# A change to a kernel

A Trainium2 kernel in raw Bass. Each change is traced through the code before it is run; then its result is given, and at the end why.

## The inputs

From the reference program:

~~~python
D_MODEL = 2048
BATCH = 1
SEQ = 256
DEPTH = 2
N_A = (DEPTH + 1) // 2
N_B = DEPTH - N_A
D_RNN = D_MODEL
LRU_BLOCK = 256
N_BLK = D_RNN // LRU_BLOCK
CONV_W = 4
LRU_C = 8.0
N_HEADS = D_MODEL // 128
NOPE_D = 128
ROPE_D = 64
QK_D = NOPE_D + ROPE_D
V_D = 128
Q_LORA = 512
KV_LORA = 512
ROPE_THETA = 10000.0
Q_BLOCK = 128
D_FF = ((8 * D_MODEL // 3 + 255) // 256) * 256
NORM_EPS = 1e-6
kernel_name = "yoco_rglru_mla_hybrid"
_drawn_inputs = setup_inputs
def setup_inputs(seed: int = 0) -> dict:
    key = jax.random.key(seed)
    ks = jax.random.split(key, 32)
    f32 = jnp.float32
    def w(k, shape, fan_in):
        return jax.random.normal(k, shape, f32) * (fan_in ** -0.5)
    def gain(k, shape):
        return 1.0 + 0.02 * jax.random.normal(k, shape, f32)
    def bias(k, shape):
        return 0.02 * jax.random.normal(k, shape, f32)
    x = jax.random.normal(ks[0], (BATCH, SEQ, D_MODEL), f32)
    offset = jax.random.randint(ks[1], (BATCH, 1), 0, 1024, dtype=jnp.int32)
    positions = offset + jnp.arange(SEQ, dtype=jnp.int32)[None, :]
    u = jax.random.uniform(ks[2], (N_A, D_RNN), f32, minval=0.9, maxval=0.999)
    a0 = u ** (1.0 / LRU_C)
    lru_lambda = jnp.log(a0) - jnp.log1p(-a0)
    return {
        "x": x,
        "positions": positions,
        "norm_mix": gain(ks[3], (DEPTH, D_MODEL)),
        "norm_ffn": gain(ks[4], (DEPTH, D_MODEL)),
        "lru_w_in": w(ks[5], (N_A, D_MODEL, 2 * D_RNN), D_MODEL),
        "lru_b_in": bias(ks[6], (N_A, 2 * D_RNN)),
        "lru_conv_w": w(ks[7], (N_A, CONV_W, D_RNN), CONV_W),
        "lru_conv_b": bias(ks[8], (N_A, D_RNN)),
        "lru_w_gate": w(ks[9], (N_A, N_BLK, LRU_BLOCK, 2 * LRU_BLOCK), LRU_BLOCK),
        "lru_b_gate": bias(ks[10], (N_A, N_BLK, 2 * LRU_BLOCK)),
        "lru_lambda": lru_lambda,
        "lru_w_out": w(ks[11], (N_A, D_RNN, D_MODEL), D_RNN),
        "lru_b_out": bias(ks[12], (N_A, D_MODEL)),
        "kv_norm_in": gain(ks[13], (D_MODEL,)),
        "w_dkv": w(ks[14], (D_MODEL, KV_LORA + ROPE_D), D_MODEL),
        "kv_latent_norm": gain(ks[15], (KV_LORA,)),
        "w_ukv": w(ks[16], (KV_LORA, N_HEADS, NOPE_D + V_D), KV_LORA),
        "k_norm": gain(ks[17], (QK_D,)),
        "w_dq": w(ks[18], (N_B, D_MODEL, Q_LORA), D_MODEL),
        "q_latent_norm": gain(ks[19], (N_B, Q_LORA)),
        "w_uq": w(ks[20], (N_B, Q_LORA, N_HEADS, QK_D), Q_LORA),
        "q_norm": gain(ks[21], (N_B, QK_D)),
        "w_o": w(ks[22], (N_B, N_HEADS * V_D, D_MODEL), N_HEADS * V_D),
        "ffn_w_in": w(ks[23], (DEPTH, D_MODEL, 2 * D_FF), D_MODEL),
        "ffn_w_out": w(ks[24], (DEPTH, D_FF, D_MODEL), D_FF),
    }
def setup_inputs(seed=0):
    import zlib
    import numpy as np
    out = dict(_drawn_inputs(seed))
    spreads = {}
    factors = {'norm_mix': 4.633,
     'norm_ffn': 2.833,
     'lru_b_gate': 8.0,
     'kv_norm_in': 8.0,
     'kv_latent_norm': 8.0,
     'k_norm': 8.0,
     'q_latent_norm': 8.0,
     'q_norm': 8.0,
     'lru_b_out': 2.974}
    for name, (base, spread) in spreads.items():
        noise = np.random.default_rng([zlib.crc32(name.encode()), seed]).standard_normal(out[name].shape)
        drawn = base * np.exp(spread * noise) if base else spread * noise
        out[name] = __import__('jax').numpy.asarray(drawn.astype(out[name].dtype))
    for name, factor in factors.items():
        out[name] = (out[name] * factor).astype(out[name].dtype)
    return out
~~~

## The kernel

This version passes the check below. Parts that the changes do not touch are left out, as marked.

~~~python
from contextlib import ExitStack
import numpy as np
import concourse.bass as bass
from concourse import mybir
F32 = mybir.dt.float32
F32R = mybir.dt.float32r
I32 = mybir.dt.int32
ALU = mybir.AluOpType
ACT = mybir.ActivationFunctionType
AX = mybir.AxisListType
P = 128
SEQ = 256
NT = SEQ // P
D = 2048
KT = D // P
FF = 5632
W = 512
KC = 4
FB = FF // W
NB = D // W
HEADS, NOPE, ROPE, QK, VD = 16, 128, 64, 192, 128
PAIRS = HEADS // 2
KV_LORA = Q_LORA = 512
DKV = KV_LORA + ROPE
HALF = DKV // 2
LT = KV_LORA // P
EPS = 1e-6
SCALE = 1.0 / float(np.sqrt(QK))
NEG = -1e30
C_REC = 0
C_GATE = C_REC + 16
C_GEL = C_GATE + 4
C_LOUT = C_GEL + 16
C_UP0 = C_LOUT + 16
C_DOWN0 = C_UP0 + 8 * FB
C_DKV = C_DOWN0 + 4 * FB
C_DQ = C_DKV + 8
C_PAIR = C_DQ + 4
C_WO = C_PAIR + 2 * PAIRS
C_UP1 = C_WO + 16
C_DOWN1 = C_UP1 + 8 * FB
CHUNKS = C_DOWN1 + 4 * FB
DOWN_C = (C_LOUT, C_DOWN0, C_WO, C_DOWN1)
DOWN_G = (4, FB, 4, FB)
# ... lines 45 to 48 left out
ROWS_A = 90
B_IN, CONV_W, CONV_B = 0, 32, 96
ROWS_B = 112
B_GATE, LAM = 0, 32
ROWS_C = 48
def act_slot(g):
    return 4 * g if g < 2 else 8 + 4 * (g % 2)
TWO_PI = (6.28125, float(np.floor((2 * np.pi - 6.28125) * 2 ** 20) / 2 ** 20))
TWO_PI += (float(2 * np.pi - sum(TWO_PI)),)
PI_DOWN = 3.1415925
def build_program(nc, a, out):
    x, positions = a["x"], a["positions"]
    ctx = ExitStack()
    with ctx:
        def sb(name, shape, dt=F32, stack=ctx):
            return stack.enter_context(nc.sbuf_tensor(name, shape, dt))
        def sem(name):
            return ctx.enter_context(nc.semaphore(name))
        h = sb("h", [P, NT, D])
        act_hi = sb("act_hi", [P, KT, SEQ], F32R)
        act_lo = sb("act_lo", [P, KT, SEQ], F32R)
        raw = sb("raw", [P, 4, KC, W])
        w_hi = sb("w_hi", [P, 4, KC, W], F32R)
        w_lo = sb("w_lo", [P, 4, KC, W], F32R)
        gtmp = sb("gtmp", [P, NT, W])
        utmp = sb("utmp", [P, 4, 260])
        ident = sb("ident", [P, P])
        mask = sb("mask", [P, 3 * P])
        cols = sb("cols", [P, 3, P])
# ... lines 78 to 82 left out
        with nc.sbuf_tensor("feat", [P, 4 * FB, SEQ], F32) as feat:
# ... lines 84 to 104 left out
            bout = sb("bout", [P, D], F32, over)
            rows = sb("rows", [P, 3, P], F32, over)
# ... lines 107 to 109 left out
            ang = sb("ang", [P, 8, NT, 32], F32, over)
            posf = sb("posf", [P, NT], F32, over)
            sp = sb("sp", [P, 6, KT], F32, over)
        feat = sb("feat_all", [P, 4 * FB, SEQ])
        flat = feat[:, :, :].rearrange("p a b -> p (a b)")
        xn = flat[:, 0:NT * D].rearrange("p (t d) -> p t d", t=NT)
        ckr = flat[:, 0:NT * DKV].rearrange("p (t d) -> p t d", t=NT)
# ... lines 117 to 121 left out
        ps = [ctx.enter_context(nc.psum_tensor(f"bank{i}", [P, W], F32)) for i in range(8)]
        SS_X, SS_D, SS_T, RS = 0, 2, 10, 12
        SS_C, RS_C, SS_Q, RS_Q, SS_KR = 20, 22, 24, 26, 28
        SS_K, RS_K, SS_QH, RS_QH = 30, 34, 38, 42
        MX, NMX, PSUMS, RPS = 46, 50, 54, 58
        SS_KR4, QK_EPS4, INV_QK4, WAIT_SLOT, POOL_SLOT = 64, 68, 72, 76, 77
        x_in = [sem(f"x_in{t}") for t in range(NT)]
        vec_in = sem("vec_in")
        rope_in = sem("rope_in")
        bout_in = sem("bout_in")
        raw_in = [sem(f"raw_in{s}") for s in range(4)]
        w_hi_done = sem("w_hi_done")
        w_lo_done = sem("w_lo_done")
        chunk_used = sem("chunk_used")
        consts = sem("consts")
        cols_mm = sem("cols_mm")
        cols_done = sem("cols_done")
        prep = sem("prep")
        rope_done = sem("rope_done")
        x_sq = sem("x_sq")
        x_rstd = sem("x_rstd")
        xn_done = sem("xn_done")
        xT_mm = sem("xT_mm")
        bout_added = sem("bout_added")
        rstd_done = sem("rstd_done")
        ms_done = sem("ms_done")
        act_hi_done = sem("act_hi_done")
        act_lo_done = sem("act_lo_done")
# ... lines 150 to 217 left out
        def vector_loads():
            yield rows[0:16, 0, :], a["norm_mix"][0].rearrange("(r c) -> r c", c=P)
            yield rows[16:32, 0, :], a["norm_ffn"][0].rearrange("(r c) -> r c", c=P)
            yield rows[32:48, 0, :], a["kv_norm_in"].rearrange("(r c) -> r c", c=P)
            yield rows[48:64, 0, :], a["norm_mix"][1].rearrange("(r c) -> r c", c=P)
            yield rows[64:80, 0, :], a["norm_ffn"][1].rearrange("(r c) -> r c", c=P)
            yield rows[80:84, 0, :], a["kv_latent_norm"].rearrange("(r c) -> r c", c=P)
            yield rows[84:88, 0, :], a["q_latent_norm"][0].rearrange("(r c) -> r c", c=P)
            yield rows[88:89, 0, :], a["k_norm"][0:NOPE].rearrange("(r c) -> r c", c=P)
            yield rows[89:90, 0, :], a["q_norm"][0, 0:NOPE].rearrange("(r c) -> r c", c=P)
            yield rows[0:32, 1, :], a["lru_b_in"][0].rearrange("(r c) -> r c", c=P)
            yield rows[32:96, 1, :], a["lru_conv_w"][0].rearrange("w (r c) -> (w r) c", c=P)
            yield rows[96:112, 1, :], a["lru_conv_b"][0].rearrange("(r c) -> r c", c=P)
            yield rows[0:32, 2, :], a["lru_b_gate"][0].rearrange("n (r c) -> (n r) c", c=P)
            yield rows[32:48, 2, :], a["lru_lambda"][0].rearrange("(r c) -> r c", c=P)
        def rope_loads():
            yield posi[:, :], positions[0].rearrange("(t p) -> p t", p=P)
            yield invf[:, :], a["inv_freq"][0:1, :].broadcast_to([P, 32])
            yield rope_g[:, 0, :], a["k_norm"][NOPE:QK].rearrange("(o d) -> o d", o=1).broadcast_to([P, ROPE])
            yield rope_g[:, 1, :], a["q_norm"][0:1, NOPE:QK].broadcast_to([P, ROPE])
        vec_loads, rope_in_loads = list(vector_loads()), list(rope_loads())
        VEC_ALL, ROPE_ALL = 16 * len(vec_loads), 16 * len(rope_in_loads)
        @block.sync
        def _(sp_):
            for t in range(NT):
                sp_.dma_start(h[:, t, :], x[0, t * P:(t + 1) * P, :]).then_inc(x_in[t], 16)
            def load(m, s, src, dst=None):
                if not (isinstance(m, int) and m == 0):
                    sp_.wait_ge(w_lo_done, 4 * m + s - 3)
                sp_.dma_start(raw[:, s, :, :] if dst is None else dst, src).then_inc(raw_in[s], 16)
            def tile_rows(w, r, c, width=W):
                return w[r:r + KC * P, :].rearrange("(k p) n -> p k n", p=P)[:, :, bass.ds(c, width)]
            w_in = a["lru_w_in"][0]
            for dst, src in vec_loads[:6]:
                sp_.dma_start(dst, src, allow_slow_non_contiguous=True).then_inc(vec_in, 16)
            for s in range(4):
                if s == 1:
                    sp_.wait_ge(vec_in, VEC_ALL)
                load(0, s, tile_rows(w_in, s * KC * P, D))
            with sp_.Fori(1, NB) as j:
                for s in range(4):
                    load(j + C_REC // 4, s, tile_rows(w_in, s * KC * P, j * W + D))
            gate_rows = a["lru_w_gate"][0].rearrange("n d e -> (n d) e")
# ... lines 261 to 265 left out
            def down(w, c0, groups):
                by_group = w.rearrange("(g k p) n -> p g k n", k=KC, p=P)
                with sp_.Fori(0, groups) as g:
                    for b in range(NB):
                        src = by_group[:, bass.ds(g, 1), :, b * W:(b + 1) * W]
                        load(g + c0 // 4, b, src.rearrange("p g k n -> p (g k) n"))
            def up(w, c0):
                with sp_.Fori(0, FB) as i:
                    for c in range(8):
                        col = i * W + (c // 4) * FF
                        load(2 * i + (c0 // 4 + c // 4), c % 4, tile_rows(w, (c % 4) * KC * P, col))
# ... lines 277 to 301 left out
        def col(row_tile, c):
            return cols[:, row_tile, c:c + 1]
        def stat(c, n=1):
            return stats[:, c:c + n]
        gain = {"x": G_MIX0, 0: G_FFN0, 1: G_KV, "mix": G_MIX1, 2: G_FFN1}
        def hT_psum(b, q):
            return ps[2 * b + q // 2][:, (q % 2) * SEQ:(q % 2 + 1) * SEQ]
        def lru_bank(idx, q):
            return ps[4 * (idx % 2) + q][:, 0:SEQ]
        def latent_psum(i, q):
            return ps[6 - 2 * i + q // 2][:, (q % 2) * SEQ:(q % 2 + 1) * SEQ]
        def kv_psum(t):
            return ps[t][:, :].rearrange("p (e d) -> p e d", e=2)
        def q_psum(t):
            return ps[2 + t][:, 0:2 * QK].rearrange("p (e d) -> p e d", e=2)
        def seen(t):
            return slice(0, P) if t == 0 else slice(P, 3 * P)
        def score_psum(e, t):
            return ps[4 + e][:, seen(t)]
        def prob(e, t):
            return probs[:, e, seen(t)]
        def mask_of(t):
            return mask[:, 0:P] if t == 0 else mask[:, P:3 * P]
        def gate_block_done(eng, n):
            if n % 2:
                eng.wait_ge(chunk_used, C_GATE + n // 2 + 1)
            else:
                eng.wait_ge(gate_half, n // 2 + 1)
# ... lines 330 to 338 left out
        def chunk_size(n):
            return 2 * DKV if C_DKV <= n < C_DQ else KC * W
        def flat_chunk(buf, s, size):
            return buf[:, s, :, :].rearrange("p k n -> p (k n)")[:, 0:size]
        @block.scalar
        def _(act):
            A = nc.scalar
            def split(m, s):
                if isinstance(m, int) and 4 * m + s >= CHUNKS:
                    return
                size = chunk_size(4 * m + s) if isinstance(m, int) else KC * W
                act.wait_ge(raw_in[s], 16 * m + 16)
                if not (isinstance(m, int) and m == 0):
                    act.wait_ge(chunk_used, 4 * m + s - 3)
                A.activation(flat_chunk(w_hi, s, size), flat_chunk(raw, s, size), ACT.Copy).then_inc(w_hi_done, 1)
            def act_tiles(kind, b):
                if kind != "x":
                    act.wait_ge(hT_mm, kind * NB + b + 1)
                for q in range(4):
                    k = 4 * b + q
                    if kind == "x" and q % 2 == 0:
                        act.wait_ge(xT_mm, k // 2 + 1)
                    A.activation(act_hi[:, k, :], hT_psum(b, q), ACT.Copy,
                                 scale=col(0, gain[kind] + k)).then_inc(act_hi_done, 1)
                    if kind == 1 and q % 2:
                        A.activation(feat[:, k - 1:k + 1, :].rearrange("p a b -> p (a b)"), ps[2 * b + q // 2][:, :],
                                     ACT.Copy).then_inc(hT_copied, 1)
            def squares(d, b):
                act.wait_ge(h_done, d * NB + b + 1)
                if d + b:
                    act.wait_ge(h_sq, d * NB + b)
# ... lines 370 to 382 left out
            def gT_out(i, n):
                act.wait_ge(gT_mm, n)
                A.activation(feat[:, bass.ds(4 * i, 2), :], ps[4][:, :].rearrange("p (a b) -> p a b", a=2),
                             ACT.Copy).then_inc(gT_act, 1)
            def down(d):
                def group(g, slot_next, last=False):
                    for b in range(NB):
                        if b == 0 and isinstance(g, int) and g == 0 and d in (1, 3):
                            gT_out(FB - 1, FB * (d // 2) + FB)
                        if b == 0 and not last:
                            stationary(d, g + 1, slot_next)
                        if last and d < 3:
                            squares(d, b)
                            if b >= 1:
                                act_tiles(d, b - 1)
                        split(g + (DOWN_C[d] // 4 + 1), b)
                if DOWN_G[d] > 4:
                    group(0, act_slot(1))
                    group(1, act_slot(2))
                    with act.Fori(0, (DOWN_G[d] - 3) // 2) as i:
                        for u in range(2):
                            group(2 * i + (2 + u), act_slot(3 + u))
                else:
                    for g in range(DOWN_G[d] - 1):
                        group(g, act_slot(g + 1))
                group(DOWN_G[d] - 1, None, last=True)
            def up(f, c0, d):
                def body(i, first):
                    for c in range(8):
                        if c == 1 and first:
                            act_tiles(d, 3)
                        if c == 0 and not first:
                            gT_out(i - 1, i + FB * f)
                        if c == 3:
                            act.wait_ge(chunk_used, 8 * i + (c0 + 4))
                            if first:
                                act.wait_ge(rstd_done, d + 1)
                            for t in range(NT):
                                k = A.activation(gtmp[:, t, :], ps[t][:, :], ACT.Silu,
                                                 scale=stat(RS + 2 * (d + 1) + t))
                            k.then_inc(silu_done, 1)
                        split(2 * i + ((c0 + c + 4) // 4), c % 4)
                        if c == 5 and isinstance(i, int) and i == FB - 1:
                            stationary(d + 1, 0, act_slot(0))
                body(0, True)
                with act.Fori(1, FB - 1) as i:
                    body(i, False)
                body(FB - 1, False)
            for dst, src in vec_loads[6:]:
                act.dma_start(dst, src, allow_slow_non_contiguous=True).then_inc(vec_in, 16)
            act.wait_ge(x_rstd, 1)
            A.activation(xn[:, 0, :], h[:, 0, :], ACT.Copy, scale=stat(RS)).then_inc(xn_done, 1)
            act.wait_ge(cols_done, 3)
            act_tiles("x", 0)
            act_tiles("x", 1)
            split(0, 0)
            split(0, 1)
            act_tiles("x", 2)
            split(0, 2)
            act_tiles("x", 3)
            split(0, 3)
            def rec_hi_block(n):
                act.wait_ge(conv_done, n // 2 + 1)
                if n == 0:
                    act.wait_ge(rope_done, 1)
                    act.wait_ge(decay_done, 1)
                if n >= 4:
                    gate_block_done(act, n - 4)
                A.activation(rec_split[:, n % 4, 0, :, :], feat[:, 2 * n:2 * n + 2, :], ACT.Copy).then_inc(rec_hi, 1)
            for n in range(C_REC, C_GATE):
                j = n // 4
# ... lines 454 to 460 left out
                    A.activation(ang[:, 7, :, :], ang[:, 4, :, :], ACT.Sin).then_inc(sin_done, 1)
                if n % 4 == 3:
                    act.wait_ge(chunk_used, n + 1)
                    if j:
                        act.wait_ge(conv_done, j)
                    for q in range(4):
                        A.activation(utmp[:, q, 3:3 + SEQ], lru_bank(j, q), ACT.Identity,
                                     bias=col(1, B_IN + KT + 4 * j + q)).then_inc(act_hi_done, 1)
                if n in (7, 11):
                    rec_hi_block(n // 4 * 2 - 2)
# ... lines 471 to 633 left out
        def _(dve):
            V = nc.vector
            def split(m, s):
                if isinstance(m, int) and 4 * m + s >= CHUNKS:
                    return
                size = chunk_size(4 * m + s) if isinstance(m, int) else KC * W
                dve.wait_ge(w_hi_done, 4 * m + s + 1)
                V.tensor_tensor(flat_chunk(w_lo, s, size), flat_chunk(raw, s, size),
                                flat_chunk(w_hi, s, size).bitcast(F32), ALU.subtract).then_inc(w_lo_done, 1)
            def lo_tile(k, src, g):
                return V.scalar_tensor_tensor(out=act_lo[:, k, :], in0=src, scalar=g,
                                              in1=act_hi[:, k, :].bitcast(F32), op0=ALU.mult, op1=ALU.subtract)
            def act_tiles(kind, b):
                for q in range(4):
                    k = 4 * b + q
                    if q % 2 == 0:
                        dve.wait_ge(act_hi_done, HI0[kind] + k + 2)
                        if kind == 1:
                            dve.wait_ge(hT_copied, k // 2 + 1)
                    lo_tile(k, hT_psum(b, q), col(0, gain[kind] + k)).then_inc(act_lo_done, 1)
            def update(d, b):
                dve.wait_ge(chunk_used, DOWN_C[d] + 4 * (DOWN_G[d] - 1) + b + 1)
                if d == 0 and b == 0:
                    dve.wait_ge(bout_added, 1)
                for t in range(NT):
                    hb = h[:, t, b * W:(b + 1) * W]
                    i = V.tensor_tensor(hb, hb, ps[2 * b + t][:, :], ALU.add)
                i.then_inc(h_done, 1)
# ... lines 662 to 669 left out
            def down(d):
                def group(g, slot_next, last=False):
                    for b in range(NB):
                        if b == 0 and isinstance(g, int) and g == 0 and d in (1, 3):
                            gT_out(FB - 1, FB * (d // 2) + FB)
                        if b == 0 and not last:
                            stationary(g + 1, slot_next, g + (DOWN_G0[d] + 2))
                        if last:
                            update(d, b)
                            if d < 3 and b >= 1:
                                act_tiles(d, b - 1)
                        split(g + (DOWN_C[d] // 4 + 1), b)
                if DOWN_G[d] > 4:
                    group(0, act_slot(1))
                    group(1, act_slot(2))
                    with dve.Fori(0, (DOWN_G[d] - 3) // 2) as i:
                        for u in range(2):
                            group(2 * i + (2 + u), act_slot(3 + u))
                else:
                    for g in range(DOWN_G[d] - 1):
                        group(g, act_slot(g + 1))
                group(DOWN_G[d] - 1, None, last=True)
                if d < 3:
                    dve.wait_ge(h_sq, NB * (d + 1))
                    if d:
                        dve.wait_ge(rstd_done, d)
                    V.tensor_reduce(stat(SS_T, 2), stat(SS_D, NT * NB).rearrange("p (t b) -> p t b", t=NT),
                                    AX.X, ALU.add).then_inc(ms_done, 1)
            def up(f, c0, d):
                def body(i, first):
                    for c in range(8):
                        if c == 1 and first:
                            act_tiles(d, 3)
                        if c == 0 and not first:
                            gT_out(i - 1, i + FB * f)
                        if c == 7:
                            dve.wait_ge(chunk_used, 8 * i + (c0 + 8))
                            dve.wait_ge(silu_done, i + (FB * f + 1))
                            for t in range(NT):
                                k = V.scalar_tensor_tensor(out=gtmp[:, t, :], in0=ps[2 + t][:, :],
                                                           scalar=stat(RS + 2 * (d + 1) + t), in1=gtmp[:, t, :],
                                                           op0=ALU.mult, op1=ALU.mult)
                            k.then_inc(g_done, 1)
                        if c == 6 and isinstance(i, int) and i == FB - 1:
                            stationary(0, act_slot(0), DOWN_G0[d + 1] + 1)
                        split(2 * i + ((c0 + c + 4) // 4), c % 4)
                body(0, True)
                with dve.Fori(1, FB - 1) as i:
                    body(i, False)
                body(FB - 1, False)
            n_prep = [0]
            def step(ins):
                n_prep[0] += 1
                ins.then_inc(prep, 1)
                dve.wait_ge(prep, n_prep[0])
            for t in range(NT):
                dve.wait_ge(x_in[t], 16)
                V.tensor_tensor_reduce(xn[:, t, :], h[:, t, :], h[:, t, :], 1.0, 0.0, ALU.mult, ALU.add,
                                       stat(SS_X + t)).then_inc(x_sq, 1)
            def reduce_angle(dst, tmp, shift, quarter):
                r, n = ang[:, dst, :, :], ang[:, tmp, :, :]
                step(V.tensor_scalar(r, ang[:, 0, :, :], float(1 / (2 * np.pi)), shift, ALU.mult, ALU.add))
                step(V.tensor_scalar(n, r, 12582912.0, None, ALU.add))
                step(V.tensor_scalar(n, n, -12582912.0, None, ALU.add))
                step(V.scalar_tensor_tensor(out=r, in0=n, scalar=-TWO_PI[0], in1=ang[:, 0, :, :],
                                            op0=ALU.mult, op1=ALU.add))
                for part in TWO_PI[1:]:
                    step(V.scalar_tensor_tensor(out=r, in0=n, scalar=-part, in1=r, op0=ALU.mult, op1=ALU.add))
                step(V.tensor_scalar(r, r, quarter, PI_DOWN, ALU.add, ALU.min))
                step(V.tensor_scalar(r, r, -PI_DOWN, None, ALU.max))
            dve.wait_ge(x_rstd, 2)
            V.tensor_scalar(xn[:, 1, :], h[:, 1, :], stat(RS + 1), None, ALU.mult).then_inc(xn_done, 1)
            for r, n_rows in enumerate((ROWS_A, ROWS_B, ROWS_C)):
                dve.wait_ge(cols_mm, r + 1)
                V.tensor_copy(cols[:, r, 0:n_rows], ps[7 - r][:, 0:n_rows]).then_inc(cols_done, 1)
            act_tiles("x", 0)
            act_tiles("x", 1)
            split(0, 0)
            split(0, 1)
            act_tiles("x", 2)
            split(0, 2)
            act_tiles("x", 3)
            split(0, 3)
            def rec_lo_block(n):
                dve.wait_ge(rec_hi, n + 1)
                V.tensor_tensor(rec_split[:, n % 4, 1, :, :], feat[:, 2 * n:2 * n + 2, :],
                                rec_split[:, n % 4, 0, :, :].bitcast(F32), ALU.subtract).then_inc(rec_lo, 1)
            def convolve(j):
                for w in (3, 2, 1, 0):
# ... lines 759 to 771 left out
                i.then_inc(conv_done, 1)
            for n in range(C_REC, C_GATE):
                if n == 0:
                    dve.wait_ge(cols_done, 3)
                    step(V.scalar_tensor_tensor(out=sp[:, 0, :], in0=cols[:, 2, LAM:LAM + KT], scalar=-1.0,
                                                in1=cols[:, 2, LAM:LAM + KT], op0=ALU.mult, op1=ALU.max))
                    V.tensor_scalar(sp[:, 2, :], cols[:, 2, LAM:LAM + KT], -1.0, 0.0, ALU.mult,
                                    ALU.max).then_inc(lam_done, 1)
                if n == 1:
                    dve.wait_ge(lam_exp, 1)
# ... lines 782 to 974 left out
        def _(pool):
            G = nc.gpsimd
            n_pool = [0]
            def step(ins):
                n_pool[0] += 1
                ins.then_inc(pool_step, 1)
                pool.wait_ge(pool_step, n_pool[0])
            for dst, src in rope_in_loads:
                pool.dma_start(dst, src, allow_slow_non_contiguous=True).then_inc(rope_in, 16)
            pool.dma_start(bout[:, :], a["lru_b_out"][0:1, :].broadcast_to([P, D])).then_inc(bout_in, 16)
            G.memset(minus_half[:, :], -0.5)
            G.memset(stat(QK_EPS4, 4), QK * EPS)
            G.memset(stat(INV_QK4, 4), 1.0 / QK)
            G.memset(utmp[:, :, 0:3], 0.0)
            G.memset(ident[:, :], 0.0)
            step(G.memset(mask[:, :], 0.0))
            G.affine_select(out=ident[:, :], in_=ident[:, :], compare_op=ALU.not_equal, fill=1.0, base=0,
                            pattern=[[-1, P]], channel_multiplier=1)
            for c in (0, 2):
                tri = mask[:, c * P:(c + 1) * P]
                i = G.affine_select(out=tri, in_=tri, compare_op=ALU.is_ge, fill=NEG, base=0,
                                    pattern=[[-1, P]], channel_multiplier=1)
            i.then_inc(consts, 1)
            def rstd(ss, rs, n, width, signal):
                step(G.tensor_scalar(stat(rs, n), stat(ss, n), 1.0 / width, EPS, ALU.mult, ALU.add))
                G.tensor_tensor(stat(rs, n), stat(rs, n), minus_half[:, 0:n], ALU.pow).then_inc(signal, 1)
            for t in range(NT):
                pool.wait_ge(x_sq, t + 1)
                rstd(SS_X + t, RS + t, 1, D, x_rstd)
            pool.wait_ge(bout_in, 16)
            pool.wait_ge(xn_done, 2)
            for t in range(NT):
                i = G.tensor_tensor(h[:, t, :], h[:, t, :], bout[:, :], ALU.add)
            i.then_inc(bout_added, 1)
            pool.wait_ge(sin_done, 1)
            for kind in range(2):
                for t in range(NT):
# ... lines 1012 to 1015 left out
                        i = G.tensor_tensor(rope_s[:, kind, t, cut], ang[:, 6 - half, t, :], rope_g[:, kind, other],
                                            ALU.mult)
            i.then_inc(rope_done, 1)
            for n in range(8):
                pool.wait_ge(act_hi_done, HI0["lru"] + 16 + 4 * (n + 1))
                G.tensor_tensor(feat[:, 2 * n:2 * n + 2, :], feat[:, 2 * n:2 * n + 2, :],
                                gi[:, 2 * (n % 2):2 * (n % 2) + 2, :], ALU.mult).then_inc(ix_done, 1)
            for d in (0, 1):
                pool.wait_ge(ms_done, d + 1)
                rstd(SS_T, RS + 2 * (d + 1), 2, D, rstd_done)
            pool.wait_ge(st_lo, DOWN_G0[2])
# ... lines 1027 to 1049 left out
        def _(pe):
            T = nc.tensor
# ... lines 1052 to 1059 left out
            def chunk_rows(buf, s, kk):
                return buf[:, s, kk, :]
# ... lines 1062 to 1102 left out
            def down(d):
                def group(g, slot, first=False, last=False):
                    for b in range(NB):
                        down_block(d, g, slot, b, first, last)
                if d != 2:
                    group(0, act_slot(0), first=True)
                if DOWN_G[d] > 4:
                    group(1, act_slot(1))
                    with pe.Fori(0, (DOWN_G[d] - 3) // 2) as i:
                        for u in range(2):
                            group(2 * i + (2 + u), act_slot(2 + u))
                else:
                    for g in range(1, DOWN_G[d] - 1):
                        group(g, act_slot(g))
                group(DOWN_G[d] - 1, act_slot(DOWN_G[d] - 1), last=True)
# ... lines 1118 to 1124 left out
            def up(f, c0, d):
                def body(i, first):
                    for c in range(8):
                        if first and c < 4:
                            pe.wait_ge(act_lo_done, LO0[d] + 4 * (c + 1))
                        if c == 0 and not first:
                            pe.wait_ge(silu_done, i + FB * f)
                        if c == 4 and not first:
                            pe.wait_ge(g_done, i + FB * f)
                        bank = 2 * (c // 4)
                        chunk(2 * i + ((c0 + c) // 4), c % 4, (ps[bank][:, :], ps[bank + 1][:, :]), 4 * (c % 4),
                              c % 4 == 0, c % 4 == 3)
                        if c == 1 and first:
                            transpose_h(d, 3)
                        if c == 0 and not first:
                            transpose_g(i + FB * f)
                body(0, True)
                with pe.Fori(1, FB) as i:
                    body(i, False)
            pe.wait_ge(consts, 1)
            pe.wait_ge(vec_in, VEC_ALL)
            for r, n_rows in enumerate((ROWS_A, ROWS_B, ROWS_C)):
                T.transpose(ps[7 - r][:, 0:n_rows], rows[0:n_rows, r, :],
                            ident[0:n_rows, 0:n_rows]).then_inc(cols_mm, 1)
            pe.wait_ge(xn_done, 2)
            for k in range(KT):
                if k == 10:
                    pe.wait_ge(cols_done, 3)
                for t in range(NT):
                    i = T.transpose(hT_psum(k // 4, k % 4)[:, t * P:(t + 1) * P], xn[:, t, k * P:(k + 1) * P],
                                    ident[:, :])
                if k % 2:
                    i.then_inc(xT_mm, 1)
            def lru_tiles(idx, s, kks, move, first, last):
                for kk in kks:
                    x_hi, x_lo = move(kk)
                    for q in range(4):
                        wh, wl = (buf[:, s, kk, q * P:(q + 1) * P] for buf in (w_hi, w_lo))
                        for n, (w_part, x_part) in enumerate(((wh, x_hi), (wh, x_lo), (wl, x_hi))):
                            i = T.matmul(lru_bank(idx, q), w_part, x_part, start=first and kk == kks[0] and n == 0,
                                         stop=last and kk == kks[-1] and n == 2)
                return i
            def in_block(idx, m, first):
                for s in range(4):
                    if first:
                        pe.wait_ge(act_lo_done, max(8, 4 * (s + 1)))
                    pe.wait_ge(w_lo_done, 4 * m + s + 1)
                    lru_tiles(idx, s, range(4), lambda kk: (act_hi[:, 4 * s + kk, :], act_lo[:, 4 * s + kk, :]),
                              s == 0, s == 3).then_inc(chunk_used, 1)
            for j in range(NB):
                if j >= 2:
                    pe.wait_ge(act_hi_done, HI0["lru"] + 4 * (j - 1))
                in_block(j, j, j == 0)
            for n in range(8):
                pe.wait_ge(act_hi_done, HI0["lru"] + 4 * (n + 3))
                pe.wait_ge(rec_lo, n + 1)
                pe.wait_ge(w_lo_done, C_GATE + n // 2 + 1)
                kks = (2 * (n % 2), 2 * (n % 2) + 1)
                i = lru_tiles(4 + n, n // 2, kks, lambda kk: (rec_split[:, n % 4, 0, kk % 2, :],
                                                              rec_split[:, n % 4, 1, kk % 2, :]), True, True)
                i.then_inc(chunk_used if n % 2 else gate_half, 1)
            with pe.Fori(0, NB // 2) as j2:
                for u in range(2):
                    pe.wait_ge(act_hi_done, 8 * j2 + (HI0["lru"] + 4 * (11 + u)))
                    in_block(u, 2 * j2 + (C_GEL // 4 + u), False)
            down(0)
            up(0, C_UP0, 0)
            down(1)
            for j in range(8):
                pe.wait_ge(act_lo_done, LO0[1] + max(8, 4 * (j // 2 + 1)))
                pe.wait_ge(w_lo_done, C_DKV + j + 1)
                for kk in range(2):
                    for hf in range(2):
                        def dkv_rows(buf, s, r):
                            return flat_chunk(buf, s, 2 * DKV)[:, r * DKV:(r + 1) * DKV]
# ... lines 1200 to 1216 left out
            def q_rows(buf, s, kk):
                return flat_chunk(buf, s, KC * 2 * QK)[:, kk * 2 * QK:(kk + 1) * 2 * QK]
# ... lines 1219 to 1298 left out
NAMES = ["x", "positions", "norm_mix", "norm_ffn", "lru_w_in", "lru_b_in", "lru_conv_w", "lru_conv_b", "lru_w_gate",
         "lru_b_gate", "lru_lambda", "lru_w_out", "lru_b_out", "kv_norm_in", "w_dkv", "kv_latent_norm", "w_ukv",
         "k_norm", "w_dq", "q_latent_norm", "w_uq", "q_norm", "w_o", "ffn_w_in", "ffn_w_out"]
def kernel(**inputs):
# ... lines 1303 to 1308 left out
    for name, arr in arrays.items():
        aps[name] = nc.dram_tensor(f"in_{name}", arr.shape, mybir.dt.from_np(arr.dtype), kind="ExternalInput").ap()
        feeds[f"in_{name}"] = arr
    out = nc.dram_tensor("out", (1, SEQ, D), F32, kind="ExternalOutput").ap()
# ... lines 1313 to 1316 left out
~~~

## The check

Each version is built for the chip and then run in the instruction-level simulator with its race detector on. The run must end, and the outputs must be finite and agree with the reference within bounds. A version can fail by a data race, a semaphore race, a deadlock, NaN or inf, wrong values, a read of memory that it has not written, or a refusal by the build. The simulator fills memory that was never written with NaN and refuses most reads of bytes that still belong to an earlier tile.

## Change 1, to the kernel above

~~~diff
--- before.py
+++ after.py
@@ -110,6 +110,7 @@
             ang = sb("ang", [P, 8, NT, 32], F32, over)
             posf = sb("posf", [P, NT], F32, over)
             sp = sb("sp", [P, 6, KT], F32, over)
+            diag = sb("diag", [P, NT, P], F32, over)
         feat = sb("feat_all", [P, 4 * FB, SEQ])
         flat = feat[:, :, :].rearrange("p a b -> p (a b)")
         xn = flat[:, 0:NT * D].rearrange("p (t d) -> p t d", t=NT)
@@ -127,6 +128,7 @@
         SS_KR4, QK_EPS4, INV_QK4, WAIT_SLOT, POOL_SLOT = 64, 68, 72, 76, 77
         x_in = [sem(f"x_in{t}") for t in range(NT)]
         vec_in = sem("vec_in")
+        vec_bc_in = sem("vec_bc_in")
         rope_in = sem("rope_in")
         bout_in = sem("bout_in")
         raw_in = [sem(f"raw_in{s}") for s in range(4)]
@@ -138,9 +140,12 @@
         cols_done = sem("cols_done")
         prep = sem("prep")
         rope_done = sem("rope_done")
-        x_sq = sem("x_sq")
+        ident_done = sem("ident_done")
+        w0_hi = sem("w0_hi")
+        w0_lo = sem("w0_lo")
+        x_sq = [sem(f"x_sq{t}") for t in range(NT)]
         x_rstd = sem("x_rstd")
-        xn_done = sem("xn_done")
+        x_diag = sem("x_diag")
         xT_mm = sem("xT_mm")
         bout_added = sem("bout_added")
         rstd_done = sem("rstd_done")
@@ -236,7 +241,7 @@
             yield rope_g[:, 0, :], a["k_norm"][NOPE:QK].rearrange("(o d) -> o d", o=1).broadcast_to([P, ROPE])
             yield rope_g[:, 1, :], a["q_norm"][0:1, NOPE:QK].broadcast_to([P, ROPE])
         vec_loads, rope_in_loads = list(vector_loads()), list(rope_loads())
-        VEC_ALL, ROPE_ALL = 16 * len(vec_loads), 16 * len(rope_in_loads)
+        VEC_A, VEC_ALL, ROPE_ALL = 16 * 9, 16 * len(vec_loads), 16 * len(rope_in_loads)
         @block.sync
         def _(sp_):
             for t in range(NT):
@@ -248,12 +253,11 @@
             def tile_rows(w, r, c, width=W):
                 return w[r:r + KC * P, :].rearrange("(k p) n -> p k n", p=P)[:, :, bass.ds(c, width)]
             w_in = a["lru_w_in"][0]
-            for dst, src in vec_loads[:6]:
-                sp_.dma_start(dst, src, allow_slow_non_contiguous=True).then_inc(vec_in, 16)
             for s in range(4):
-                if s == 1:
-                    sp_.wait_ge(vec_in, VEC_ALL)
                 load(0, s, tile_rows(w_in, s * KC * P, D))
+                if s == 0:
+                    for dst, src in vec_loads[9:]:
+                        sp_.dma_start(dst, src, allow_slow_non_contiguous=True).then_inc(vec_bc_in, 16)
             with sp_.Fori(1, NB) as j:
                 for s in range(4):
                     load(j + C_REC // 4, s, tile_rows(w_in, s * KC * P, j * W + D))
@@ -306,6 +310,10 @@
         gain = {"x": G_MIX0, 0: G_FFN0, 1: G_KV, "mix": G_MIX1, 2: G_FFN1}
         def hT_psum(b, q):
             return ps[2 * b + q // 2][:, (q % 2) * SEQ:(q % 2 + 1) * SEQ]
+        def xT_psum(b, q):
+            return ps[4 + 2 * (b % 2) + q // 2][:, (q % 2) * SEQ:(q % 2 + 1) * SEQ]
+        def cols_psum(r, n):
+            return ps[7][:, 0:n] if r == 0 else ps[r - 1][:, SEQ:SEQ + n]
         def lru_bank(idx, q):
             return ps[4 * (idx % 2) + q][:, 0:SEQ]
         def latent_psum(i, q):
@@ -358,7 +366,7 @@
                     k = 4 * b + q
                     if kind == "x" and q % 2 == 0:
                         act.wait_ge(xT_mm, k // 2 + 1)
-                    A.activation(act_hi[:, k, :], hT_psum(b, q), ACT.Copy,
+                    A.activation(act_hi[:, k, :], xT_psum(b, q) if kind == "x" else hT_psum(b, q), ACT.Copy,
                                  scale=col(0, gain[kind] + k)).then_inc(act_hi_done, 1)
                     if kind == 1 and q % 2:
                         A.activation(feat[:, k - 1:k + 1, :].rearrange("p a b -> p (a b)"), ps[2 * b + q // 2][:, :],
@@ -428,23 +436,35 @@
                 with act.Fori(1, FB - 1) as i:
                     body(i, False)
                 body(FB - 1, False)
-            for dst, src in vec_loads[6:]:
+            for dst, src in vec_loads[:9]:
                 act.dma_start(dst, src, allow_slow_non_contiguous=True).then_inc(vec_in, 16)
-            act.wait_ge(x_rstd, 1)
-            A.activation(xn[:, 0, :], h[:, 0, :], ACT.Copy, scale=stat(RS)).then_inc(xn_done, 1)
-            act.wait_ge(cols_done, 3)
-            act_tiles("x", 0)
-            act_tiles("x", 1)
-            split(0, 0)
-            split(0, 1)
-            act_tiles("x", 2)
-            split(0, 2)
-            act_tiles("x", 3)
-            split(0, 3)
+            act.wait_ge(x_in[1], 16)
+            A.activation(xn[:, 1, :], h[:, 1, :], ACT.Square, accum_out=stat(SS_X + 1)).then_inc(x_sq[1], 1)
+            def first_split(kk):
+                act.wait_ge(raw_in[0], 16)
+                A.activation(w_hi[:, 0, kk, :], raw[:, 0, kk, :],
+                             ACT.Copy).then_inc(w_hi_done if kk == KC - 1 else w0_hi, 1)
+            def first_tile(k):
+                act.wait_ge(xT_mm, k // 2 + 1)
+                A.activation(act_hi[:, k, :], xT_psum(0, k), ACT.Copy,
+                             scale=col(0, gain["x"] + k)).then_inc(act_hi_done, 1)
+            first_split(0)
+            first_split(1)
+            act.wait_ge(cols_done, 1)
+            first_tile(0)
+            first_tile(1)
+            first_split(2)
+            first_tile(2)
+            first_split(3)
+            first_tile(3)
+            for b in range(1, 4):
+                split(0, b)
+                act_tiles("x", b)
             def rec_hi_block(n):
                 act.wait_ge(conv_done, n // 2 + 1)
                 if n == 0:
                     act.wait_ge(rope_done, 1)
+                    act.wait_ge(bout_added, 1)
                     act.wait_ge(decay_done, 1)
                 if n >= 4:
                     gate_block_done(act, n - 4)
@@ -461,6 +481,7 @@
                     A.activation(ang[:, 7, :, :], ang[:, 4, :, :], ACT.Sin).then_inc(sin_done, 1)
                 if n % 4 == 3:
                     act.wait_ge(chunk_used, n + 1)
+                    act.wait_ge(cols_done, 3)
                     if j:
                         act.wait_ge(conv_done, j)
                     for q in range(4):
@@ -650,7 +671,8 @@
                         dve.wait_ge(act_hi_done, HI0[kind] + k + 2)
                         if kind == 1:
                             dve.wait_ge(hT_copied, k // 2 + 1)
-                    lo_tile(k, hT_psum(b, q), col(0, gain[kind] + k)).then_inc(act_lo_done, 1)
+                    lo_tile(k, xT_psum(b, q) if kind == "x" else hT_psum(b, q),
+                            col(0, gain[kind] + k)).then_inc(act_lo_done, 1)
             def update(d, b):
                 dve.wait_ge(chunk_used, DOWN_C[d] + 4 * (DOWN_G[d] - 1) + b + 1)
                 if d == 0 and b == 0:
@@ -722,10 +744,9 @@
                 n_prep[0] += 1
                 ins.then_inc(prep, 1)
                 dve.wait_ge(prep, n_prep[0])
-            for t in range(NT):
-                dve.wait_ge(x_in[t], 16)
-                V.tensor_tensor_reduce(xn[:, t, :], h[:, t, :], h[:, t, :], 1.0, 0.0, ALU.mult, ALU.add,
-                                       stat(SS_X + t)).then_inc(x_sq, 1)
+            dve.wait_ge(x_in[0], 16)
+            V.tensor_tensor_reduce(xn[:, 0, :], h[:, 0, :], h[:, 0, :], 1.0, 0.0, ALU.mult, ALU.add,
+                                   stat(SS_X)).then_inc(x_sq[0], 1)
             def reduce_angle(dst, tmp, shift, quarter):
                 r, n = ang[:, dst, :, :], ang[:, tmp, :, :]
                 step(V.tensor_scalar(r, ang[:, 0, :, :], float(1 / (2 * np.pi)), shift, ALU.mult, ALU.add))
@@ -737,19 +758,36 @@
                     step(V.scalar_tensor_tensor(out=r, in0=n, scalar=-part, in1=r, op0=ALU.mult, op1=ALU.add))
                 step(V.tensor_scalar(r, r, quarter, PI_DOWN, ALU.add, ALU.min))
                 step(V.tensor_scalar(r, r, -PI_DOWN, None, ALU.max))
-            dve.wait_ge(x_rstd, 2)
-            V.tensor_scalar(xn[:, 1, :], h[:, 1, :], stat(RS + 1), None, ALU.mult).then_inc(xn_done, 1)
-            for r, n_rows in enumerate((ROWS_A, ROWS_B, ROWS_C)):
+            def columns(r, n_rows):
                 dve.wait_ge(cols_mm, r + 1)
-                V.tensor_copy(cols[:, r, 0:n_rows], ps[7 - r][:, 0:n_rows]).then_inc(cols_done, 1)
-            act_tiles("x", 0)
-            act_tiles("x", 1)
-            split(0, 0)
-            split(0, 1)
-            act_tiles("x", 2)
-            split(0, 2)
-            act_tiles("x", 3)
-            split(0, 3)
+                V.tensor_copy(cols[:, r, 0:n_rows], cols_psum(r, n_rows)).then_inc(cols_done, 1)
+            columns(0, ROWS_A)
+            dve.wait_ge(ident_done, 1)
+            for t in range(NT):
+                dve.wait_ge(x_rstd, t + 1)
+                V.tensor_scalar(diag[:, t, :], ident[:, :], stat(RS + t), None, ALU.mult).then_inc(x_diag, 1)
+            def first_split(kk):
+                if kk < KC - 1:
+                    dve.wait_ge(w0_hi, kk + 1)
+                else:
+                    dve.wait_ge(w_hi_done, 1)
+                V.tensor_tensor(w_lo[:, 0, kk, :], raw[:, 0, kk, :], w_hi[:, 0, kk, :].bitcast(F32),
+                                ALU.subtract).then_inc(w_lo_done if kk == KC - 1 else w0_lo, 1)
+            def first_tile(k):
+                dve.wait_ge(act_hi_done, k + 1)
+                lo_tile(k, xT_psum(0, k), col(0, gain["x"] + k)).then_inc(act_lo_done, 1)
+            first_split(0)
+            first_split(1)
+            dve.wait_ge(cols_done, 1)
+            first_tile(0)
+            first_tile(1)
+            first_split(2)
+            first_tile(2)
+            first_split(3)
+            first_tile(3)
+            for b in range(1, 4):
+                split(0, b)
+                act_tiles("x", b)
             def rec_lo_block(n):
                 dve.wait_ge(rec_hi, n + 1)
                 V.tensor_tensor(rec_split[:, n % 4, 1, :, :], feat[:, 2 * n:2 * n + 2, :],
@@ -772,6 +810,8 @@
                 i.then_inc(conv_done, 1)
             for n in range(C_REC, C_GATE):
                 if n == 0:
+                    columns(1, ROWS_B)
+                    columns(2, ROWS_C)
                     dve.wait_ge(cols_done, 3)
                     step(V.scalar_tensor_tensor(out=sp[:, 0, :], in0=cols[:, 2, LAM:LAM + KT], scalar=-1.0,
                                                 in1=cols[:, 2, LAM:LAM + KT], op0=ALU.mult, op1=ALU.max))
@@ -979,33 +1019,29 @@
                 n_pool[0] += 1
                 ins.then_inc(pool_step, 1)
                 pool.wait_ge(pool_step, n_pool[0])
-            for dst, src in rope_in_loads:
-                pool.dma_start(dst, src, allow_slow_non_contiguous=True).then_inc(rope_in, 16)
-            pool.dma_start(bout[:, :], a["lru_b_out"][0:1, :].broadcast_to([P, D])).then_inc(bout_in, 16)
+            step(G.memset(ident[:, :], 0.0))
+            G.affine_select(out=ident[:, :], in_=ident[:, :], compare_op=ALU.not_equal, fill=1.0, base=0,
+                            pattern=[[-1, P]], channel_multiplier=1).then_inc(ident_done, 1)
             G.memset(minus_half[:, :], -0.5)
             G.memset(stat(QK_EPS4, 4), QK * EPS)
             G.memset(stat(INV_QK4, 4), 1.0 / QK)
             G.memset(utmp[:, :, 0:3], 0.0)
-            G.memset(ident[:, :], 0.0)
             step(G.memset(mask[:, :], 0.0))
-            G.affine_select(out=ident[:, :], in_=ident[:, :], compare_op=ALU.not_equal, fill=1.0, base=0,
-                            pattern=[[-1, P]], channel_multiplier=1)
             for c in (0, 2):
                 tri = mask[:, c * P:(c + 1) * P]
                 i = G.affine_select(out=tri, in_=tri, compare_op=ALU.is_ge, fill=NEG, base=0,
                                     pattern=[[-1, P]], channel_multiplier=1)
             i.then_inc(consts, 1)
+            for dst, src in rope_in_loads:
+                pool.dma_start(dst, src, allow_slow_non_contiguous=True).then_inc(rope_in, 16)
             def rstd(ss, rs, n, width, signal):
                 step(G.tensor_scalar(stat(rs, n), stat(ss, n), 1.0 / width, EPS, ALU.mult, ALU.add))
                 G.tensor_tensor(stat(rs, n), stat(rs, n), minus_half[:, 0:n], ALU.pow).then_inc(signal, 1)
             for t in range(NT):
-                pool.wait_ge(x_sq, t + 1)
+                pool.wait_ge(x_sq[t], 1)
                 rstd(SS_X + t, RS + t, 1, D, x_rstd)
-            pool.wait_ge(bout_in, 16)
-            pool.wait_ge(xn_done, 2)
-            for t in range(NT):
-                i = G.tensor_tensor(h[:, t, :], h[:, t, :], bout[:, :], ALU.add)
-            i.then_inc(bout_added, 1)
+            pool.wait_ge(chunk_used, 1)
+            pool.dma_start(bout[:, :], a["lru_b_out"][0:1, :].broadcast_to([P, D])).then_inc(bout_in, 16)
             pool.wait_ge(sin_done, 1)
             for kind in range(2):
                 for t in range(NT):
@@ -1016,6 +1052,11 @@
                         i = G.tensor_tensor(rope_s[:, kind, t, cut], ang[:, 6 - half, t, :], rope_g[:, kind, other],
                                             ALU.mult)
             i.then_inc(rope_done, 1)
+            pool.wait_ge(bout_in, 16)
+            pool.wait_ge(xT_mm, 8)
+            for t in range(NT):
+                i = G.tensor_tensor(h[:, t, :], h[:, t, :], bout[:, :], ALU.add)
+            i.then_inc(bout_added, 1)
             for n in range(8):
                 pool.wait_ge(act_hi_done, HI0["lru"] + 16 + 4 * (n + 1))
                 G.tensor_tensor(feat[:, 2 * n:2 * n + 2, :], feat[:, 2 * n:2 * n + 2, :],
@@ -1141,20 +1182,27 @@
                 body(0, True)
                 with pe.Fori(1, FB) as i:
                     body(i, False)
-            pe.wait_ge(consts, 1)
-            pe.wait_ge(vec_in, VEC_ALL)
-            for r, n_rows in enumerate((ROWS_A, ROWS_B, ROWS_C)):
-                T.transpose(ps[7 - r][:, 0:n_rows], rows[0:n_rows, r, :],
+            def columns(r, n_rows):
+                T.transpose(cols_psum(r, n_rows), rows[0:n_rows, r, :],
                             ident[0:n_rows, 0:n_rows]).then_inc(cols_mm, 1)
-            pe.wait_ge(xn_done, 2)
-            for k in range(KT):
-                if k == 10:
-                    pe.wait_ge(cols_done, 3)
-                for t in range(NT):
-                    i = T.transpose(hT_psum(k // 4, k % 4)[:, t * P:(t + 1) * P], xn[:, t, k * P:(k + 1) * P],
-                                    ident[:, :])
-                if k % 2:
-                    i.then_inc(xT_mm, 1)
+            def transpose_x(b):
+                if b == 0:
+                    pe.wait_ge(x_diag, 2)
+                elif b == 1:
+                    pe.wait_ge(cols_done, 1)
+                else:
+                    pe.wait_ge(act_lo_done, 4 * (b - 1))
+                for q in range(4):
+                    for t in range(NT):
+                        k = 4 * b + q
+                        i = T.matmul(xT_psum(b, q)[:, t * P:(t + 1) * P], h[:, t, k * P:(k + 1) * P], diag[:, t, :],
+                                     start=True, stop=True)
+                    if q % 2:
+                        i.then_inc(xT_mm, 1)
+            pe.wait_ge(ident_done, 1)
+            pe.wait_ge(vec_in, VEC_A)
+            columns(0, ROWS_A)
+            transpose_x(0)
             def lru_tiles(idx, s, kks, move, first, last):
                 for kk in kks:
                     x_hi, x_lo = move(kk)
@@ -1164,17 +1212,38 @@
                             i = T.matmul(lru_bank(idx, q), w_part, x_part, start=first and kk == kks[0] and n == 0,
                                          stop=last and kk == kks[-1] and n == 2)
                 return i
-            def in_block(idx, m, first):
+            def in_tiles(idx, s, kks):
+                return lru_tiles(idx, s, kks, lambda kk: (act_hi[:, 4 * s + kk, :], act_lo[:, 4 * s + kk, :]),
+                                 s == 0 and kks[0] == 0, s == 3 and kks[-1] == 3)
+            def in_block(idx, m):
                 for s in range(4):
-                    if first:
-                        pe.wait_ge(act_lo_done, max(8, 4 * (s + 1)))
                     pe.wait_ge(w_lo_done, 4 * m + s + 1)
-                    lru_tiles(idx, s, range(4), lambda kk: (act_hi[:, 4 * s + kk, :], act_lo[:, 4 * s + kk, :]),
-                              s == 0, s == 3).then_inc(chunk_used, 1)
-            for j in range(NB):
+                    in_tiles(idx, s, range(4)).then_inc(chunk_used, 1)
+            for kk in range(KC):
+                if kk < KC - 1:
+                    pe.wait_ge(w0_lo, kk + 1)
+                else:
+                    pe.wait_ge(w_lo_done, 1)
+                pe.wait_ge(act_lo_done, kk + 1)
+                i = in_tiles(0, 0, (kk,))
+                if kk == 1:
+                    transpose_x(1)
+            i.then_inc(chunk_used, 1)
+            pe.wait_ge(vec_bc_in, VEC_ALL - VEC_A)
+            columns(1, ROWS_B)
+            columns(2, ROWS_C)
+            for s in range(1, 4):
+                pe.wait_ge(act_lo_done, 4 * (s + 1))
+                pe.wait_ge(w_lo_done, s + 1)
+                i = in_tiles(0, s, (0, 1))
+                if s < 3:
+                    transpose_x(s + 1)
+                i = in_tiles(0, s, (2, 3))
+                i.then_inc(chunk_used, 1)
+            for j in range(1, NB):
                 if j >= 2:
                     pe.wait_ge(act_hi_done, HI0["lru"] + 4 * (j - 1))
-                in_block(j, j, j == 0)
+                in_block(j, j)
             for n in range(8):
                 pe.wait_ge(act_hi_done, HI0["lru"] + 4 * (n + 3))
                 pe.wait_ge(rec_lo, n + 1)
@@ -1186,7 +1255,7 @@
             with pe.Fori(0, NB // 2) as j2:
                 for u in range(2):
                     pe.wait_ge(act_hi_done, 8 * j2 + (HI0["lru"] + 4 * (11 + u)))
-                    in_block(u, 2 * j2 + (C_GEL // 4 + u), False)
+                    in_block(u, 2 * j2 + (C_GEL // 4 + u))
             down(0)
             up(0, C_UP0, 0)
             down(1)
~~~

### Trace

1. Hunks in order.
- `diag` [P, NT, P] F32 is added on `over`.
- Semaphores: `vec_bc_in`, `ident_done`, `w0_hi`, `w0_lo`, `x_diag` are added, `x_sq` is split per token tile, and `xn_done` is removed.
- Vector loads: nine go on the scalar queue (`VEC_A` = 144), five on sync under `vec_bc_in`.
- `xT_psum` uses banks 4 to 7. `cols_psum` uses bank 7, then columns from 256 of banks 0 and 1.
- Scalar: a Square of tile 1, chunk 0 in quarters, tiles one by one, new waits on `bout_added` and `cols_done`.
- Vector: one square sum, `diag`, quarters, and `columns(1)`, `columns(2)` moved to n == 0.
- Pool: identity first, bias load and bias add later.
- PE: normalising transposes by matmul against `diag`, interleaved with input block 0.

2. Names and arrival counts. The first nine vector loads fill `rows[0:90, 0, :]` (16+16+16+16+16+4+4+1+1 = 90), and PE waits for 9 × 16 = 144 before `columns(0, ROWS_A)`. The other five give 80 on `vec_bc_in`, and PE waits `VEC_ALL - VEC_A` = 224 − 144 = 80. Both are full counts on one semaphore each, so no early pass exists.

3. Does anything read `diag` or `ident` early? Pool steps the memset, then `affine_select` raises `ident_done`. Vector waits `ident_done` and `x_rstd` t+1 before writing `diag`, and PE waits `x_diag` 2. These are closed.
The matmul computes `h` slice transposed times a diagonal: out[c, p] = h[p, c] · rstd[p]. The operands are fp32 SBUF and the output is a 128 × 128 PSUM tile, which is the intended normalised transpose. `start=True` on the second half of a bank clears bits only, and each of these groups is one matmul, so the first half keeps its data.

4. Square sums. Vector fills `stat(SS_X)`, scalar fills `stat(SS_X + 1)` through `accum_out`, each with its own semaphore. Pool waits on each before `rstd`. The full `xn` outputs are scratch in different halves. The bias add on `h` waits `xT_mm` 8, which comes after the last PE read of `h`, and both square sums precede that through `x_rstd` and `x_diag`. No early overwrite of `h` remains.

5. Can the opening deadlock? PE does `columns(0)`, `transpose_x(0)`, then kk = 0 needs `w0_lo` 1 and `act_lo_done` 1. Scalar gives quarters 0 and 1, then tiles 0 and 1; vector follows the same order. At kk = 1 PE issues `transpose_x(1)`, which waits `cols_done` 1, already given. kk = 2 needs `w0_lo` 3, kk = 3 needs `w_lo_done` 1. For s = 1 PE needs `act_lo_done` 8, served by the transposes of b = 1. Inside s = 1 it issues b = 2, giving 12, and inside s = 2 b = 3, giving 16. `columns(1)` on vector follows all of these and waits on `cols_mm` 2, which PE has already raised. Every wait has a producer ahead of it.

6. Bank reuse among the x tiles. b = 2 reuses banks 4 and 5; PE waits `act_lo_done` 4, and vector's low tiles follow the scalar reads. b = 3 waits 8 for banks 6 and 7. Block j = 1 uses banks 4 to 7 and comes after s = 3, where `act_lo_done` 16 was waited for. Bank data there is safe.

7. First tiles: vector's `first_tile(k)` waits `act_hi_done` k + 1, while the general path waits for k + 2 at even q. Tile 0 and tile 1 share bank 4. Vector may read columns 0:256 while scalar reads 256:512. The Trainium skill's PSUM page counts two engines reading one bank and quadrant together as a collision. There is no byte overlap, so whether the check reports it depends on its detector; it stays a live second candidate.

8. Now `cols_psum(1)` = `ps[0][:, 256:368]` and `cols_psum(2)` = `ps[1][:, 256:304]`. Block 0 accumulates in `lru_bank(0, q)` = `ps[q][:, 0:256]`. Is a group open there when the columns are transposed?
In PE order: `in_tiles(0, 0, (kk,))` for kk 0..3, with start true only at kk = 0, n = 0. `stop` is reached only at s = 3, kk = 3. Then `columns(1, ROWS_B)` and `columns(2, ROWS_C)` run. Then s = 1 starts with `start` false, because `s == 0 and kks[0] == 0` is false. So groups q = 0 and q = 1 are open in banks 0 and 1 across these two transposes.

9. What does the transpose do to those groups? It passes no start argument, and its default flag is not printed. The PSUM page of the Trainium skill says a transpose is a TensorE write, and that a write with the first-matmul flag clears written bits over the whole 2 KiB bank on each quadrant it writes. The outputs span 128 partitions, so all four quadrants are hit. A transpose has to overwrite whatever stale bits stand on its columns, and the kernel's other transposes reuse banks whose bits stand, so it must act as an opening write.
The data in `ps[0][:, 0:256]` stays, but its bits are clear. At s = 1, kk = 0, n = 0 the matmul overwrites. The sum over the first four k tiles (512 of 2048 input rows) is lost for q = 0 and q = 1. Banks 2 and 3 are untouched.

10. Is the lost part visible? `lru_bank(0, 0)` and `(0, 1)` go into `utmp` with the bias, then to the convolution: 256 of 2048 recurrent channels miss a quarter of the input product. On a chip the values stay finite, and this is the same on every schedule.

11. Vector's read at n == 0, `V.tensor_copy(cols[:, r, ...], cols_psum(r, ...))`, has no order against PE's s = 1 to 3 matmuls writing `ps[0][:, 0:256]`. The columns differ, but bank and quadrants are shared, so it is another collision if bank conflicts are reported, with no byte overlap.

12. Space: `diag` adds 1 KiB per partition on `over`, whose position and overlays are in left-out lines, so no total is formed. `mask` loses PE's wait on `consts`; pool writes it ahead of its `x_rstd` signals on the same queue, and the later reader is in left-out code.

13. Weighing: the cleared bits in banks 0 and 1 are met on every schedule and on a chip lead to finite wrong values. The bank sharing in steps 7 and 11 is the alternative, a race report if the detector works by bank. The forecast is wrong values.

Verdict before the run: it gives wrong values (chance of passing: 22 in 100).

### Result

The version failed with a data race.

~~~text
PsumBankConflict: PSUM bank conflict (core 0): DVE READ(bank4) and the earlier Activation READ(bank4) both use PSUM bank 4, partitions 0-31, and nothing orders them: the earlier instruction is Activation instruction #14 and engine DVE is only synchronized with Activation instructions through #13.
Prior Instruction I-570 : ACT Activation wait:S[xT_mm]>=1 out=[dt.float32r@act_hi_set+256:[[4096, 128], [1, 256]]] in=[dt.float32@bank4_set+256:[[512, 128], [1, 256]], 0, dt.float32@cols_set+1:[[384, 128], [1, 1]], 0] func=ActivationFunctionType.Copy  update:S[act_hi_done]++1
Current Instruction I-2033 : DVE TensorScalarPtr wait:S[act_hi_done]>=1 out=[dt.float32r@act_lo_set:[[4096, 128], [1, 256]]] in=[dt.float32@bank4_set:[[512, 128], [1, 256]], dt.float32@cols_set:[[384, 128], [1, 1]], dt.float32@act_hi_set:[[4096, 128], [1, 256]]] op0=AluOpType.mult reverse0=False op1=AluOpType.subtract reverse1=False apply_transpose=False is_tensor_scalar_addr=False is_scalar_tensor_tensor=True is_tensor_tensor_scan=False negate_second_output=False  update:S[act_lo_done]++1
~~~

## Trying a fix

Step 7 found it: I-2033 is vector's `first_tile(0)`, released by `act_hi_done` 1; I-570 is scalar's `first_tile(1)`, still reading bank 4. Each pair needs the even count. Steps 9 and 11 show the same bank sharing in `columns(1)` and `columns(2)`, mended by issuing them after block 0.

~~~diff
--- before.py
+++ after.py
@@ -775,5 +775,5 @@
                                 ALU.subtract).then_inc(w_lo_done if kk == KC - 1 else w0_lo, 1)
             def first_tile(k):
-                dve.wait_ge(act_hi_done, k + 1)
+                dve.wait_ge(act_hi_done, k - k % 2 + 2)
                 lo_tile(k, xT_psum(0, k), col(0, gain["x"] + k)).then_inc(act_lo_done, 1)
             first_split(0)
@@ -1230,7 +1230,4 @@
                     transpose_x(1)
             i.then_inc(chunk_used, 1)
-            pe.wait_ge(vec_bc_in, VEC_ALL - VEC_A)
-            columns(1, ROWS_B)
-            columns(2, ROWS_C)
             for s in range(1, 4):
                 pe.wait_ge(act_lo_done, 4 * (s + 1))
@@ -1241,4 +1238,7 @@
                 i = in_tiles(0, s, (2, 3))
                 i.then_inc(chunk_used, 1)
+            pe.wait_ge(vec_bc_in, VEC_ALL - VEC_A)
+            columns(1, ROWS_B)
+            columns(2, ROWS_C)
             for j in range(1, NB):
                 if j >= 2:
~~~

Vector now waits for counts 2, 2, 4, 4, and scalar waits for nothing of vector's there. The columns follow the closed groups; scalar's `cols_done` 3 orders vector's reads before its own reads of banks 0 and 1, and block 2 waits for scalar. Vector's wait for `cols_mm` 2 needs only work it has already issued. Left-out overlays on `over` remain the main risk, so passing is likely but not sure. Chance of passing: 80 in 100.

The patched version passed the check.

The run confirms a pass in the simulator (not on a chip) with both mends; neither was run alone. By the code, the first mend orders the reported pair of reads. Given up: one-tile following, and columns inside block 0. "Same bank sharing" misfits step 9, one engine's cleared bits. "Scalar waits for nothing of vector's" overlooks `act.wait_ge(cols_done, 1)`; "only work it has already issued" omits sync's loads under `vec_bc_in`.

## Why change 1 failed

The Trainium skill's PSUM page gives the rule: two engines may not access one bank × quadrant unordered, reads included. Before change 1 two tiles shared a bank too, but Vector's `act_tiles` waited for k + 2 at even q. On a chip the page measures `PSUM_COLLISION` and wrong data for a ScalarE read beside a VectorE read, even at disjoint columns.

The trace in hindsight. Step 7 found the pair, but kept it only as a second candidate: "There is no byte overlap, so whether the check reports it depends on its detector". The PSUM rule already counts reads at disjoint columns. Step 13 repeated the doubt and ranked it below wrong values.

Step 9's "it must act as an opening write" is inferred from an unprinted default; the loss was not run. Steps 10 and 13 state that loss as certain. Step 11's Vector read beside PE writes is a likely second conflict under the same rule, not run either. Its range "s = 1 to 3" is too wide: Vector reaches that read only after the x tiles of b = 3, which PE transposes after the first half of s = 2, so only the second half of s = 2 and s = 3 are unordered against it.

The patched version has neither: both transposes follow the last matmul of block 0, scalar reads banks 0 and 1 only after `cols_done` 3, and block j = 2 waits for those scalar reads.

To carry over. When a change lets one engine follow another tile by tile through PSUM, check whether the next tile shares the bank. If it shares the bank and a quadrant, a wait for the current tile alone leaves the two engines unordered in one bank × quadrant, which counts as a conflict even between reads of disjoint columns.
